# A change to a kernel

A Trainium2 kernel in Tile for eight cores. Each change is traced through the code before it is run; then its result is given, and at the end why.

## The inputs

From the reference program:

~~~python
D_MODEL = 1024
BATCH = 1
SEQ = 512
DEPTH = 1
NSA_HEADS = 8
NSA_KV_GROUPS = 2
NSA_HEAD_DIM = 64
CMP_LEN = 32
CMP_STRIDE = 16
CMP_HIDDEN = 256
SEL_BLOCK = 64
SEL_TOPK = 16
WINDOW = 512
MLA_HEADS = 8
MLA_NOPE = 64
MLA_ROPE = 32
MLA_V = 64
MLA_Q_RANK = 384
MLA_KV_RANK = 256
ROPE_THETA = 10000.0
D_FF = 4 * D_MODEL
Q_BLOCK = 128
EPS = 1e-6
FORCE_BONUS = 1000.0
NSA_HG = NSA_HEADS // NSA_KV_GROUPS
NSA_Q_DIM = NSA_HEADS * NSA_HEAD_DIM
NSA_KV_DIM = NSA_KV_GROUPS * NSA_HEAD_DIM
IN_SPLITS = (NSA_Q_DIM, NSA_KV_DIM, NSA_KV_DIM, NSA_KV_DIM, NSA_KV_DIM, NSA_KV_DIM, NSA_KV_DIM,
             3 * NSA_HEADS, MLA_Q_RANK, MLA_KV_RANK, MLA_ROPE, D_MODEL, D_MODEL)
IN_DIM = sum(IN_SPLITS)
kernel_name = 'hybrid_nsa_mla_gated_block'
_drawn_inputs = setup_float32
def setup_float32(seed: int = 0) -> dict:
    key = jax.random.key(0)
    ks = jax.random.split(key, 24)
    f32 = jnp.float32
    def nrm(k, shape, scale):
        return jax.random.normal(k, (DEPTH,) + shape, f32) * scale
    def gain(k, n):
        return 1.0 + 0.05 * jax.random.normal(k, (DEPTH, n), f32)
    dqk = MLA_NOPE + MLA_ROPE
    return {
        'x': jax.random.normal(ks[0], (BATCH, SEQ, D_MODEL), f32),
        'c': jax.random.normal(ks[1], (BATCH, D_MODEL), f32),
        'w_ada': nrm(ks[2], (D_MODEL, 6 * D_MODEL), 0.5 * D_MODEL ** -0.5),
        'b_ada': nrm(ks[3], (6 * D_MODEL,), 0.01),
        'g_mix': gain(ks[4], D_MODEL),
        'w_in': nrm(ks[5], (D_MODEL, IN_DIM), D_MODEL ** -0.5),
        'pe_ck': nrm(ks[6], (CMP_LEN, NSA_HEAD_DIM), 0.1),
        'w_ck1': nrm(ks[7], (CMP_LEN * NSA_HEAD_DIM, CMP_HIDDEN), (CMP_LEN * NSA_HEAD_DIM) ** -0.5),
        'w_ck2': nrm(ks[8], (CMP_HIDDEN, NSA_HEAD_DIM), CMP_HIDDEN ** -0.5),
        'pe_cv': nrm(ks[9], (CMP_LEN, NSA_HEAD_DIM), 0.1),
        'w_cv1': nrm(ks[10], (CMP_LEN * NSA_HEAD_DIM, CMP_HIDDEN), (CMP_LEN * NSA_HEAD_DIM) ** -0.5),
        'w_cv2': nrm(ks[11], (CMP_HIDDEN, NSA_HEAD_DIM), CMP_HIDDEN ** -0.5),
        'g_cq': gain(ks[12], MLA_Q_RANK),
        'w_uq': nrm(ks[13], (MLA_Q_RANK, MLA_HEADS * dqk), MLA_Q_RANK ** -0.5),
        'g_ckv': gain(ks[14], MLA_KV_RANK),
        'w_uk': nrm(ks[15], (MLA_KV_RANK, MLA_HEADS * MLA_NOPE), MLA_KV_RANK ** -0.5),
        'w_uv': nrm(ks[16], (MLA_KV_RANK, MLA_HEADS * MLA_V), MLA_KV_RANK ** -0.5),
        'w_o_nsa': nrm(ks[17], (NSA_Q_DIM, D_MODEL), NSA_Q_DIM ** -0.5),
        'w_o_mla': nrm(ks[18], (MLA_HEADS * MLA_V, D_MODEL), (MLA_HEADS * MLA_V) ** -0.5),
        'w_out': nrm(ks[19], (D_MODEL, D_MODEL), D_MODEL ** -0.5),
        'g_mlp': gain(ks[20], D_MODEL),
        'w_fc1': nrm(ks[21], (D_MODEL, D_FF), D_MODEL ** -0.5),
        'w_fc2': nrm(ks[22], (D_FF, D_MODEL), D_FF ** -0.5),
        'g_final': 1.0 + 0.05 * jax.random.normal(ks[23], (D_MODEL,), f32),
    }
def setup_float32(seed=0):
    import zlib
    import numpy as np
    out = dict(_drawn_inputs(seed))
    spreads = {}
    factors = {'b_ada': 3.367,
     'g_mix': 4.93,
     'pe_ck': 8.0,
     'w_ck1': 2.674,
     'pe_cv': 6.42,
     'g_cq': 8.0,
     'g_ckv': 8.0,
     'g_mlp': 3.844}
    for name, (base, spread) in spreads.items():
        noise = np.random.default_rng([zlib.crc32(name.encode()), seed]).standard_normal(out[name].shape)
        drawn = base * np.exp(spread * noise) if base else spread * noise
        out[name] = __import__('jax').numpy.asarray(drawn.astype(out[name].dtype))
    for name, factor in factors.items():
        out[name] = (out[name] * factor).astype(out[name].dtype)
    return out
def setup_inputs():
    return {k: jnp.asarray(v).astype(jnp.bfloat16) for k, v in setup_float32(0).items()}
~~~

## The kernel

This version passes the check below. Parts that the changes do not touch are left out, as marked.

~~~python
import numpy as np
from concourse import mybir, bass
RG = [list(range(8))]
ACT = mybir.ActivationFunctionType
ALU = mybir.AluOpType
AX = mybir.AxisListType
BF = mybir.dt.bfloat16
FH = mybir.dt.float16
F32 = mybir.dt.float32
EPS = 1e-6
BIG = 1e30
def input_shard_spec():
    a = ("core_a", "core_b", "hbm")
    b = ("core_b", "hbm")
    return {
        "c": (None, a),
        "w_ada": (None, a, None),
        "w_uq": (None, None, a),
        "w_uk": (None, None, a),
        "w_uv": (None, None, a),
        "w_ck1": (None, b, None),
        "w_cv1": (None, b, None),
# ... lines 23 to 30 left out
C_ONE, C_QM, C_SLOPE, C_VAL = 0, 8, 10, 11
NT = 12
H_MQ, H_BLK, H_FOLD, H_CE = 0, 128, 256, 320
NH = 352
# ... lines 35 to 66 left out
def kernel(tc, ins, outs):
    nc = tc.nc
    V, A, P, T, SP = nc.vector, nc.scalar, nc.gpsimd, nc.tensor, nc.sync
# ... lines 70 to 78 left out
    with tc.sbuf_pool(name="sb", bufs=1) as sb, tc.sbuf_pool(name="rot", bufs=3) as rot, tc.psum_pool(name="ps", bufs=2) as ps:
        def S(shape, dt, name):
            return sb.tile(shape, dt, name=name)
        def PT(tag, shape=(128, 512), dt=F32):
            return ps.tile(list(shape), dt, tag=tag, name=tag)
# ... lines 84 to 91 left out
        i16 = S([128, 128], FH, "i16")
# ... lines 93 to 95 left out
        A.dma_start(out=adaw[:, 0:2048], in_=ins["w_ada"][0][:, 0:2048])
        A.dma_start(out=x_sb[:, 0], in_=x_tok[:, 0])
# ... lines 98 to 104 left out
        AB = S([128, 8, 16], F32, "AB")
        AC = S([128, 8, 32], F32, "AC")
        L = S([128, 8, 512], FH, "L")
        LS = S([128, 8, 4], F32, "LS")
        KX = S([128, 2, 512], FH, "KX")
        VG = S([128, 8, 154], FH, "VG")
        HC = S([128, 8, 4, 31], FH, "HC")
        O = [S([128, 8, 256], BF, f"O{i}") for i in range(2)]
        Y = [S([128, 8, 256], BF, f"Y{i}") for i in range(2)]
        X2 = [S([128, 8, 256], BF, f"X2{i}") for i in range(2)]
        XS = S([128, 8, 4], F32, "XS")
        XF = S([128, 4, 128], BF, "XF")
        RS = [S([128, 8, 128], BF, f"RS{i}") for i in range(4)]
        OT = [S([128, 1024], BF, f"OT{i}") for i in range(4)]
# ... lines 119 to 137 left out
        ) as cc:
            sems = list(cc.sems)
            def exch(dst, src, repeat=None, rearrange=None, sizes=None):
                sm = sems.pop(0)
                inc = cc.remote_dma_broadcast_einops(dst, src, remote_sem=sm, repeat=repeat, rearrange=rearrange, sizes=sizes)
                cc.wait_inc(sm, inc, acquire=[dst])
            AG = "R p f -> S p R f"
            with tc.manual_schedule(engines={mybir.EngineType.PE, mybir.EngineType.Activation, mybir.EngineType.DVE, mybir.EngineType.SP}):
# ... lines 146 to 156 left out
                exch(AB[:], ab_mine[:], repeat=AG)
                def warm(n, src):
                    wp = PT("m")
                    for i in range(n):
                        T.matmul(wp[:], lhsT=adaw[:, 0:128], rhs=src, start=True, stop=True)
# ... lines 162 to 182 left out
                def col(lo, n):
                    return win[:, :, bass.ds(lo, n)]
                def loads(gate, *pairs, eng=SP):
                    for o_, i_ in pairs:
                        d = eng.dma_start(out=o_, in_=i_)
                        tc.add_manual_dep(d.ins, gate.ins.name, mybir.DependencyInfo(mybir.DependencyClass.Sync, mybir.DependencyReason.DATA), reason="loads behind an exchange")
# ... lines 189 to 225 left out
                def sq_act(xi, acc_, n):
                    A.activation(out=xj[:, 0, 0:n], in_=xi, func=ACT.Square, accum_out=acc_)
                def sq_dve(xi, acc_, n):
                    V.scalar_tensor_tensor(out=xj[:, 1, 0:n], in0=xi, scalar=1.0, in1=xi, op0=ALU.mult, op1=ALU.mult, accum_out=acc_)
# ... lines 230 to 240 left out
                def diag_act(o_, sc):
                    A.activation(out=o_, in_=i16[:], func=ACT.Copy, scale=sc)
                def diag_dve(o_, sc):
                    V.tensor_scalar(out=o_, in0=i16[:], scalar1=sc, scalar2=None, op0=ALU.mult)
# ... lines 245 to 247 left out
                def make_h(k):
                    xp_ = PT("ab"[k % 2])
                    for tt in range(4):
                        T.matmul(xp_[:, tt * 128:(tt + 1) * 128], lhsT=x_sb[:, tt, k * 128:(k + 1) * 128], rhs=dx[:, tt], start=True, stop=True)
                    if k % 2 == 0:
                        V.tensor_scalar(out=hT[:, k], in0=xp_[:], scalar1=Amix[:, k:k + 1], scalar2=mod[:, k:k + 1], op0=ALU.mult, op1=ALU.add)
                    else:
                        A.activation(out=hT[:, k], in_=xp_[:], func=ACT.Identity, scale=Amix[:, k:k + 1], bias=mod[:, k:k + 1])
                def proj(pt, w):
                    return [lambda k=k: T.matmul(pt, lhsT=w(k), rhs=hT[:, k], start=(k == 0), stop=(k == 7)) for k in range(8)]
                def run(*lists):
                    n = max(len(l) for l in lists)
                    pos = [0] * len(lists)
                    for i in range(n):
                        for j, l in enumerate(lists):
                            while pos[j] < len(l) and pos[j] * n < (i + 1) * len(l):
                                l[pos[j]]()
                                pos[j] += 1
# ... lines 266 to 281 left out
                A.activation(out=vmine[:, 0:130].rearrange("p (v d) -> p v d", v=2)[:, :, 0:64], in_=zv[:, 0:128].rearrange("p (v d) -> p v d", v=2), func=ACT.Copy)
                A.activation(out=vmine[:, 130:154], in_=zv[:, 128:152], func=ACT.Copy)
                exch(VG[:], vmine[:], repeat=AG)
                A.activation(out=expd[:], in_=phalf[:, 0:1], func=ACT.Exp)
                loads(
# ... lines 287 to 300 left out
                QZ = S([128, 512], FH, "QZ")
                V.tensor_scalar(out=QZ[0:64, :], in0=qk[0:64, :], scalar1=core[0:64, C_QM:C_QM + 1], scalar2=None, op0=ALU.mult)
                V.tensor_scalar(out=QZ[64:128, :], in0=qk[0:64, :], scalar1=core[64:128, C_QM:C_QM + 1], scalar2=None, op0=ALU.mult)
                bj = PT("m")
                T.matmul(bj[:], lhsT=ones16[0:1, :], rhs=jrow[:], start=True, stop=True)
                BJ = S([128, 512], F32, "BJ")
                A.activation(out=BJ[:], in_=bj[:], func=ACT.Copy, scale=core[:, C_SLOPE:C_SLOPE + 1])
                V.scalar_tensor_tensor(out=BJ[:, 384:512], in0=hc[:, H_MQ:H_MQ + 128], scalar=BIG, in1=BJ[:, 384:512], op0=ALU.mult, op1=ALU.add)
                BZ = S([128, 512], F32, "BZ")
                P.memset(BZ[:, 0:384], 0.0)
                P.tensor_scalar(out=BZ[:, 384:512], in0=hc[:, H_MQ:H_MQ + 128], scalar1=BIG, scalar2=None, op0=ALU.mult)
                cmb = S([128, 4, 31], F32, "cmb")
                P.tensor_scalar(out=cmb[:], in0=hc[:, NH:NH + 124].rearrange("p (t c) -> p t c", c=31), scalar1=BIG, scalar2=None, op0=ALU.mult)
                cej = S([128, 31], F32, "cej")
                P.tensor_scalar(out=cej[:], in0=hc[:, H_CE:H_CE + 31], scalar1=core[:, C_SLOPE:C_SLOPE + 1], scalar2=None, op0=ALU.mult)
                P.tensor_tensor(out=cmb[:], in0=cmb[:], in1=cej[:].unsqueeze(1).to_broadcast([128, 4, 31]), op=ALU.add)
                i32 = S([128, 128], F32, "i32")
                P.tensor_copy(out=i32[:], in_=i16[:])
                blk = S([128, 128], F32, "blk")
                P.tensor_copy(out=blk[:], in_=hc[:, H_BLK:H_BLK + 128])
                P.memset(wt[0:64, 0:512], -1.0)
                VM = S([128, 4, 65], FH, "VM")
                P.memset(VM[:, :, 64:65], 1.0)
                VC = S([31, 65], FH, "VC")
                P.memset(VC[:, 64:65], 1.0)
                one24 = S([128, 3, 8], F32, "one24")
                for i in range(3):
# ... lines 328 to 330 left out
                zl = PT("c")
                run(proj(zl[:], lambda k: wl[:, k, :]))
                lat = S([128, 512], FH, "lat")
                sql = S([128, 512], BF, "sql")
                A.activation(out=sql[:], in_=zl[:], func=ACT.Square)
                A.activation(out=lat[:], in_=zl[:], func=ACT.Copy, scale=gvec[:, 0:1])
                ck2 = ins["w_ck2"][0].rearrange("(s p) d -> p s d", p=128)
                cv2 = ins["w_cv2"][0].rearrange("(s p) d -> p s d", p=128)
                def branch(q, k, v, nm, bias, dve_copies, tags="aaaa", qscale=None):
                    st = {}
                    nb = S([128, 4], F32, nm + "nb")
                    js, ps_, pt = {}, {}, {}
                    def smax(qt):
                        n = (qt + 1) * 128
                        s = PT(tags[qt])
                        T.matmul(s[:, 0:n], lhsT=q[:, qt * 128:n], rhs=k(0, n), start=True, stop=True)
                        j = js[qt] = rot.tile([128, 512], F32, tag="j", name="j", bufs=4)
                        V.tensor_tensor_reduce(out=j[:, 0:n], in0=s[:, 0:n], in1=bias[:, 384 - qt * 128:512], scale=1.0, scalar=3.0e38, op0=ALU.add, op1=ALU.min, accum_out=nb[:, qt:qt + 1])
                    def sexp(qt):
                        n = (qt + 1) * 128
                        p = ps_[qt] = rot.tile([128, 512], FH, tag="p", name="p", bufs=4)
                        A.activation(out=p[:, 0:n], in_=js[qt][:, 0:n], func=ACT.Exp, scale=-1.0 if qscale is None else qscale[1][:, qt:qt + 1], bias=nb[:, qt:qt + 1])
                    def sbias(qt):
                        V.tensor_tensor(out=nb[:, qt:qt + 1], in0=nb[:, qt:qt + 1], in1=qscale[0][:, qt:qt + 1], op=ALU.mult)
                    def turn(qt):
                        n = (qt + 1) * 128
                        tp = PT("b", dt=FH)
                        for kt in range(qt + 1):
                            T.transpose(tp[:, kt * 128:(kt + 1) * 128], ps_[qt][:, kt * 128:(kt + 1) * 128], i16[:])
                        t = pt[qt] = rot.tile([128, 512], FH, tag="pt", name="pt", bufs=9)
                        if qt in dve_copies:
                            V.tensor_copy(t[:, 0:n], tp[:, 0:n])
                        else:
                            A.activation(out=t[:, 0:n], in_=tp[:, 0:n], func=ACT.Copy)
                    def pv(qt):
                        if qscale is None:
                            key, i, w = "o", qt, 4
                        else:
                            key, i, w = qt // 2, qt % 2, 2
                        if key not in st:
                            st[key] = PT("c", (128, w, 65))
                        for kt in range(qt + 1):
                            T.matmul(st[key][:, i], lhsT=pt[qt][:, kt * 128:(kt + 1) * 128], rhs=v(kt), start=(kt == 0), stop=(kt == qt))
                    def F(fn):
                        return [lambda i=i: fn(i) for i in range(4)]
                    return F(smax), F(sexp), F(turn), F(pv), F(sbias), st
                def vg(br):
                    return lambda kt: VG[:, bass.ds(pe_group + kt, 1), br * 65:br * 65 + 65].rearrange("p o d -> p (o d)")
                def norm(den, gcol, nm):
                    w = S([128, 4], F32, nm + "rw")
                    V.reciprocal(w[:], den)
                    V.tensor_tensor(out=w[:], in0=w[:], in1=gate[:, :, gcol], op=ALU.mult)
                    return w
                def add_branch(o, w, dst, qts=range(4)):
                    for qt in qts:
                        V.scalar_tensor_tensor(out=dst[:, qt, 0:64], in0=o[:, qt, 0:64], scalar=w[:, qt:qt + 1], in1=acc[:, qt], op0=ALU.mult, op1=ALU.add)
                def bc(w):
                    return w[:].unsqueeze(2).to_broadcast([128, 4, 64])
                QM = S([128, 512], FH, "QM")
                KM = S([128, 512], FH, "KM")
                o_tok = S([128, 4, 128], BF, "o_tok")
                acc = S([128, 4, 64], F32, "acc")
                gate = S([128, 4, 3], F32, "gate")
                s_max, s_exp, s_turn, s_pv, _, s_st = branch(QZ, lambda a, b: KX[:, 0, a:b], vg(0), "s", BJ, ())
                w_max, w_exp, w_turn, w_pv, _, w_st = branch(QZ, lambda a, b: KX[:, 1, a:b], vg(1), "w", BJ, ())
                rq = S([128, 4], F32, "rq")
                rqn = S([128, 4], F32, "rqn")
                m_max, m_exp, m_turn, m_pv, m_bias, m_st = branch(QM, lambda a, b: KM[:, a:b], lambda kt: VM[:, kt], "m", BZ, (0, 1), "aacc", (rq, rqn))
                zc = PT("c", (128, 248))
                zcm = [lambda k=k: T.matmul(zc[:], lhsT=wkc[:, k], rhs=hTf[:, bass.ds(pe_off + k * 512, 496)].rearrange("p (c e) -> p c e", e=16)[:, :, 0:8], start=(k == 0), stop=(k == 7)) for k in range(8)]
                s_max[0]()
                s_exp[0]()
                s_max[1]()
                zcm[0]()
                zcm[1]()
                lsp = PT("m", (128, 4))
                for tt in range(4):
                    T.matmul(lsp[:, tt:tt + 1], lhsT=sql[:, tt * 128:(tt + 1) * 128], rhs=onesb[:], start=True, stop=True)
                ls_mine = S([128, 4], F32, "ls_mine")
                V.tensor_copy(ls_mine[:], lsp[:])
                exch(LS[:], ls_mine[:], repeat=AG)
                exch(L[:], lat[:], repeat=AG)
                kab = S([128, 512], FH, "kab")
                V.tensor_tensor(out=kab[64:96, :], in0=qk[96:128, :], in1=wt[96:128, 1024:1536], op=ALU.mult)
# ... lines 415 to 424 left out
                V.tensor_scalar(out=lsum[:, 0], in0=lsum[:, 0], scalar1=96.0 / 384, scalar2=96.0 * EPS, op0=ALU.mult, op1=ALU.add)
                rk16 = S([128, 4], FH, "rk16")
                P.tensor_tensor(out=rk16[:], in0=lsum[:, 1], in1=mhalf[:, 0:4], op=ALU.pow)
                P.tensor_tensor(out=rq[:], in0=lsum[:, 0], in1=mhalf[:, 0:4], op=ALU.pow)
                P.tensor_scalar(out=rqn[:], in0=rq[:], scalar1=-1.0, scalar2=None, op0=ALU.mult)
                Fk = S([128, 248], FH, "Fk")
                Fv = S([128, 248], FH, "Fv")
                P.memset(Fk[64:128, 247:248], 0.0)
                P.memset(Fv[0:64, 247:248], 0.0)
                g_f = A.activation(out=Fk[0:64, :], in_=zc[0:64, :], func=ACT.Copy)
                A.activation(out=Fv[64:128, :], in_=zc[64:128, :], func=ACT.Copy)
                s_exp[2]()
                s_exp[3]()
# ... lines 438 to 442 left out
                    (w2c[:, 0, :, 64:128], ck2),
                    (w2c[:, 1, :, 0:64], cv2),
                )
                tg = S([128, 2, 512], BF, "tg")
                w_max[0]()
                s_turn[0]()
                w_max[1]()
                w_exp[0]()
                s_turn[1]()
                warm(2, hT[:, 0])
                hidq = PT("m", (128, 2, 2, 32))
                for kv, F in ((0, Fk), (1, Fv)):
                    for h2 in range(2):
                        for a in range(4):
                            T.matmul(hidq[:, kv, h2, 31:32], lhsT=w1c[:, kv, a, h2 * 128:(h2 + 1) * 128], rhs=pe16[:, kv * 4 + a:kv * 4 + a + 1], start=(a == 0), stop=(a == 3))
                        for a in range(4):
                            T.matmul(hidq[:, kv, h2, 0:31], lhsT=w1c[:, kv, a, h2 * 128:(h2 + 1) * 128], rhs=F[:].rearrange("p (c e) -> p c e", e=8)[:, :, 2 * a], start=(a == 0), stop=(a == 3))
                krf = PT("c")
                T.matmul(krf[64:128, :], lhsT=hc[64:128, H_FOLD:H_FOLD + 64], rhs=kab[64:128, :], start=True, stop=True)
                A.activation(out=KM[64:128, :], in_=krf[64:128, :], func=ACT.Copy)
                V.tensor_copy(uq[:, :, 96:112], uq[:, :, 80:96])
                V.tensor_copy(uq[:, :, 112:128], uq[:, :, 64:80])
                hbias = S([128, 4], F32, "hbias")
                V.tensor_copy(hbias[:], hidq[:, :, :, 31].rearrange("p k h -> p (k h)"))
                hpart = S([128, 4, 31], FH, "hpart")
                g_hid = V.tensor_tensor(out=hpart[:], in0=hidq[:, :, :, 0:31].rearrange("p k h c -> p (k h) c"), in1=hbias[:].unsqueeze(2).to_broadcast([128, 4, 31]), op=ALU.add)
                exch(HC[:], hpart[:], repeat="R p v f -> S p R v f")
                gt24 = S([128, 4, 3, 8], F32, "gt24")
                P.tensor_tensor(out=gt24[:].rearrange("p t i h -> p t (i h)"), in0=VG[:, 0:4, 130:154], in1=one24[:].rearrange("p i h -> p (i h)").unsqueeze(1).to_broadcast([128, 4, 24]), op=ALU.mult)
                s_turn[2]()
                w_exp[1]()
                loads(
                    g_hid,
                    (wg[:, :, 0, :], col(pid * 128 + 1976, 128)),
                    (wg[:, :, 1, :], col(pid * 128 + 3000, 128)),
                    (adaw[:, 2048:4096], ins["w_ada"][0][:, 2048:4096]),
                    (adaw[:, 4096:6144], ins["w_ada"][0][:, 4096:6144]),
                    (wo[0:64], ins["w_o_nsa"][0].rearrange("(s p) n -> p s n", p=64)),
                    (wo[64:128], ins["w_o_mla"][0].rearrange("(s p) n -> p s n", p=64)),
                    (xr[:], x_tok[:, :, bass.ds(pid * 128, 128)]),
                    (w1[:, 0:2], w1v[:, 0:2]),
                )
                w_max[2]()
                V.tensor_reduce(out=gate[:].rearrange("p t i -> p (t i)"), in_=gt24[:].rearrange("p t i h -> p (t i) h"), axis=AX.X, op=ALU.add)
                qp, kp = PT("a"), PT("c")
                for s in range(3):
                    T.matmul(qp[:], lhsT=uq[:, s], rhs=L[:, s], start=(s == 0), stop=(s == 2))
                V.tensor_tensor(out=QM[:], in0=qp[:], in1=wt[:, 0:512], op=ALU.mult)
                rkp = PT("m")
                for tt in range(4):
                    T.matmul(rkp[0:64, tt * 128:(tt + 1) * 128], lhsT=rk16[:, tt:tt + 1].to_broadcast([128, 64]), rhs=i16[:], start=True, stop=True)
                rkb = S([64, 512], F32, "rkb")
                A.activation(out=rkb[:], in_=rkp[0:64, :], func=ACT.Copy)
                for s in range(2):
                    T.matmul(kp[0:64, :], lhsT=ukv[:, s, 0:64], rhs=L[:, 3 + s], start=(s == 0), stop=(s == 1))
                V.tensor_tensor(out=KM[0:64, :], in0=kp[0:64, :], in1=rkb[:], op=ALU.mult)
                s_turn[3]()
                w_exp[2]()
                w_max[3]()
                hsum = PT("m", (128, 4, 31))
                for i in range(4):
                    T.matmul(hsum[:].rearrange("p v c -> p (v c)"), lhsT=i16[:], rhs=HC[:, bass.ds(pe_group + i, 1)].rearrange("p o v c -> p (o v c)"), start=(i == 0), stop=(i == 3))
                hth = S([128, 4, 31], FH, "hth")
                A.activation(out=hth[:], in_=hsum[:], func=ACT.Tanh, scale=0.5)
                A.activation(out=gate[:], in_=gate[:], func=ACT.Tanh, scale=0.5)
                P.tensor_scalar(out=gate[:], in0=gate[:], scalar1=0.5, scalar2=0.5, op0=ALU.mult, op1=ALU.add)
                P.tensor_tensor(out=gate[:, 0, 0:1], in0=gate[:, 0, 0:1], in1=core[:, C_VAL:C_VAL + 1], op=ALU.mult)
                w_turn[0]()
                m_max[0]()
                m_max[1]()
                w_exp[3]()
                hid = S([128, 4, 31], FH, "hid")
                V.scalar_tensor_tensor(out=hid[:], in0=hth[:], scalar=1.0, in1=hsum[:], op0=ALU.add, op1=ALU.mult)
                w_turn[1]()
                ckp = PT("m", (128, 2, 64))
                for h2 in range(2):
                    T.matmul(ckp[:, 0, 0:31], lhsT=w2c[:, 0, h2], rhs=hid[:, h2], start=(h2 == 0), stop=(h2 == 1))
                for h2 in range(2):
                    T.matmul(ckp[0:31, 1, :], lhsT=hid[:, 2 + h2], rhs=w2c[:, 1, h2, 0:64], start=(h2 == 0), stop=(h2 == 1))
                m_bias[0]()
                m_exp[0]()
                m_max[2]()
                m_bias[1]()
                m_exp[1]()
                KC = S([128, 31], FH, "KC")
                V.tensor_scalar(out=KC[:], in0=ckp[:, 0, 0:31], scalar1=0.5, scalar2=None, op0=ALU.mult)
                V.tensor_scalar(out=VC[:, 0:64], in0=ckp[0:31, 1, :], scalar1=0.5, scalar2=None, op0=ALU.mult)
                m_max[3]()
                m_bias[2]()
                w_turn[2]()
                m_exp[2]()
                m_bias[3]()
                zg0 = PT("a")
                pg0 = proj(zg0[:], lambda k: wg[:, k, 0])
                zg1 = PT("a")
                pg1 = proj(zg1[:], lambda k: wg[:, k, 1])
                vp = PT("m", (128, 4, 64))
                for tt in range(4):
                    for s in range(2):
                        T.matmul(vp[:, tt], lhsT=L[:, 3 + s, tt * 128:(tt + 1) * 128], rhs=ukv[:, s, 64:128], start=(s == 0), stop=(s == 1))
                run(s_pv)
                V.tensor_tensor(out=VM[:, :, 0:64], in0=vp[:], in1=rk16[:].unsqueeze(2).to_broadcast([128, 4, 64]), op=ALU.mult)
                w_turn[3]()
                m_exp[3]()
                m_turn[0]()
                pg = pg0 + pg1
                def g(n):
                    for _ in range(n):
                        pg.pop(0)()
                g(2)
                cs = PT("m", (128, 4, 31))
                for qt in range(4):
                    T.matmul(cs[:, qt], lhsT=QZ[:, qt * 128:(qt + 1) * 128], rhs=KC[:], start=True, stop=True)
                csm = S([128, 4, 31], F32, "csm")
                V.tensor_tensor(out=csm[:], in0=cs[:], in1=cmb[:], op=ALU.add)
                cnb = S([128, 4], F32, "cnb")
                V.tensor_reduce(out=cnb[:], in_=csm[:], axis=AX.X, op=ALU.min)
                V.tensor_tensor(out=csm[:], in0=cnb[:].unsqueeze(2).to_broadcast([128, 4, 31]), in1=csm[:], op=ALU.subtract)
                m_turn[1]()
                g(1)
                run(w_pv)
                cp = S([128, 4, 31], FH, "cp")
                A.activation(out=cp[:], in_=csm[:], func=ACT.Exp)
                sw = norm(s_st["o"][:, :, 64], 1, "s")
                V.tensor_tensor(out=acc[:], in0=s_st["o"][:, :, 0:64], in1=bc(sw), op=ALU.mult)
                m_turn[2]()
                m_turn[3]()
                ctp = PT("m", (31, 512))
                for qt in range(4):
                    T.matmul(ctp[:, qt * 128:(qt + 1) * 128], lhsT=cp[:, qt], rhs=i16[:], start=True, stop=True)
                cpt = S([31, 512], FH, "cpt")
                A.activation(out=cpt[:], in_=ctp[:], func=ACT.Copy)
                m_pv[0]()
                m_pv[1]()
                g(2)
                co = PT("m", (128, 4, 65))
                for qt in range(4):
                    T.matmul(co[:, qt], lhsT=cpt[:, qt * 128:(qt + 1) * 128], rhs=VC[:], start=True, stop=True)
                ww = norm(w_st["o"][:, :, 64], 2, "w")
                add_branch(w_st["o"], ww, acc)
                m_pv[2]()
                m_pv[3]()
                adap2 = PT("b", (128, 32))
                for b in range(32):
                    T.matmul(adap2[:, b:b + 1], lhsT=adaw[:, (b + 16) * 128:(b + 17) * 128], rhs=ccol[:], start=True, stop=True)
                ac_mine = S([128, 32], F32, "ac_mine")
                mw = S([128, 4], F32, "mrw")
                for hf in range(2):
                    V.reciprocal(mw[:, 2 * hf:2 * hf + 2], m_st[hf][:, :, 64])
                cw = norm(co[:, :, 64], 0, "c")
                for hf in range(2):
                    add_branch(co, cw, o_tok, range(2 * hf, 2 * hf + 2))
                    for i in range(2):
                        A.activation(out=o_tok[:, 2 * hf + i, 64:128], in_=m_st[hf][:, i, 0:64], func=ACT.Copy, scale=mw[:, 2 * hf + i:2 * hf + i + 1])
                    g(2)
                    otp = PT("m", (128, 256), BF)
                    for t2 in range(2):
                        T.transpose(otp[:, t2 * 128:(t2 + 1) * 128], o_tok[:, 2 * hf + t2], ib[:])
                    om = S([128, 256], BF, f"om{hf}")
                    g_o = A.activation(out=om[:], in_=otp[:], func=ACT.Copy)
                    exch(O[hf][:], om[:], repeat=AG)
                    if hf == 0:
                        V.tensor_copy(ac_mine[:], adap2[:])
                        exch(AC[:], ac_mine[:], repeat=AG)
                xrp = PT("m", (128, 512), BF)
                for tt in range(4):
                    T.transpose(xrp[:, tt * 128:(tt + 1) * 128], xr[:, tt], ib[:])
                g(len(pg))
                xrT = S([128, 512], BF, "xrT")
                A.activation(out=xrT[:], in_=xrp[:], func=ACT.Copy)
                A.activation(out=tg[:, 0], in_=zg0[:], func=ACT.Tanh, scale=0.5)
                A.activation(out=tg[:, 1], in_=zg1[:], func=ACT.Tanh, scale=0.5)
                A.activation(out=expd[:], in_=phalf[:, 0:1], func=ACT.Sqrt)
                loads(
                    g_o,
                    (wout[:], ins["w_out"][0].rearrange("(s p) n -> p s n", p=128)),
                    (w1[:, 2:4], w1v[:, 2:4]),
                )
                V.tensor_reduce(out=mod[:, 16:48], in_=AC[:].rearrange("p r c -> p c r"), axis=AX.X, op=ALU.add)
                V.tensor_tensor(out=mod[:, 16:48], in0=mod[:, 16:48], in1=prmT[:, 16:48], op=ALU.add)
                modh = S([128, 24], FH, "modh")
# ... lines 624 to 633 left out
                gfw = S([128, 8, 16], F32, "gfw")
                V.tensor_copy(gfw[:], prmT[:, 104:112].unsqueeze(2).to_broadcast([128, 8, 16]))
                xrA = BJ
                V.tensor_scalar(out=xrA[:], in0=xrT[:], scalar1=Aown[:, 0:1], scalar2=None, op0=ALU.mult)
                y_mine = S([128, 512], BF, "y_mine")
                x2_mine = S([128, 512], BF, "x2_mine")
                hs = [slice(0, 256), slice(256, 512)]
                for hf in range(2):
                    pa, pb = PT("a", (128, 256)), PT("b", (128, 256))
                    for s in range(8):
                        T.matmul(pa[:], lhsT=wo[0:64, s], rhs=O[hf][0:64, s], start=(s == 0), stop=(s == 7))
                        T.matmul(pb[:], lhsT=wo[64:128, s], rhs=O[hf][64:128, s], start=(s == 0), stop=(s == 7))
                    t1 = rot.tile([128, 256], FH, tag="t1", name="t1", bufs=2)
                    t2 = rot.tile([128, 256], FH, tag="t2", name="t2", bufs=2)
                    V.scalar_tensor_tensor(out=t1[:], in0=tg[:, 0, hs[hf]], scalar=1.0, in1=pa[:], op0=ALU.add, op1=ALU.mult)
                    V.scalar_tensor_tensor(out=t2[:], in0=tg[:, 1, hs[hf]], scalar=1.0, in1=pb[:], op0=ALU.add, op1=ALU.mult)
                    g_y = V.tensor_tensor(out=y_mine[:, hs[hf]], in0=t1[:], in1=t2[:], op=ALU.add)
                    exch(Y[hf][:], y_mine[:, hs[hf]], repeat=AG)
                gtr = S([128, 1024], FH, "gtr")
                for i in range(2):
                    gtp = PT("c")
                    for k in range(4):
                        T.matmul(gtp[:, k * 128:(k + 1) * 128], lhsT=modh[:, 16 + 4 * i + k:17 + 4 * i + k].to_broadcast([128, 128]), rhs=i16[:], start=True, stop=True)
                    A.activation(out=gtr[:, 512 * i:512 * i + 512], in_=gtp[:], func=ACT.Copy)
                gF = S([128, 128], F32, "gF")
                gfp = PT("m", (128, 128))
                T.matmul(gfp[:], lhsT=gfw[:].rearrange("p c a -> p (c a)"), rhs=i32[:], start=True, stop=True)
                A.activation(out=gF[:], in_=gfp[:], func=ACT.Copy)
                loads(
                    g_y,
                    (w1[:, 4:6], w1v[:, 4:6]),
                    (w1[:, 6:8], w1v[:, 6:8]),
                )
                warm(3, hT[:, 0])
                x2s = S([128, 512], BF, "x2s")
                sq2 = S([128, 512], BF, "sq2")
                sp2 = PT("m", (128, 4))
                for hf in range(2):
                    xp = PT("a", (128, 256))
                    for s in range(8):
                        T.matmul(xp[:], lhsT=wout[:, s], rhs=Y[hf][:, s], start=(s == 0), stop=(s == 7))
                    V.scalar_tensor_tensor(out=x2s[:, hs[hf]], in0=xp[:], scalar=gtaA[:, 0:1], in1=xrA[:, hs[hf]], op0=ALU.mult, op1=ALU.add)
                    exch(X2[hf][:], x2s[:, hs[hf]], repeat=AG)
                    V.scalar_tensor_tensor(out=x2_mine[:, hs[hf]], in0=xp[:], scalar=gta[:, 0:1], in1=xrT[:, hs[hf]], op0=ALU.mult, op1=ALU.add)
                    A.activation(out=sq2[:, hs[hf]], in_=x2_mine[:, hs[hf]], func=ACT.Square)
                warm(4, hT[:, 0])
                for tt in range(4):
                    T.matmul(sp2[:, tt:tt + 1], lhsT=sq2[:, tt * 128:(tt + 1) * 128], rhs=onesb[:], start=True, stop=True)
                xs_mine = S([128, 4], F32, "xs_mine")
                V.tensor_copy(xs_mine[:], sp2[:])
                exch(XS[:], xs_mine[:], repeat=AG)
                xtp2 = PT("m", (128, 4, 128), BF)
                for tt in range(4):
                    T.transpose(xtp2[:, tt], x2_mine[:, tt * 128:(tt + 1) * 128], ib[:])
                xf_mine = S([128, 4, 128], BF, "xf_mine")
                g_xf = V.tensor_copy(xf_mine[:], xtp2[:])
                exch(XF[:], xf_mine[:], rearrange="R (S a) t e -> S (R a) t e")
                bcp = PT("m", (128, 4))
                for m in range(4):
                    for k in range(8):
                        T.matmul(bcp[:, m:m + 1], lhsT=w1[:, k, m * 128:(m + 1) * 128], rhs=modh[:, k:k + 1], start=(k == 0), stop=(k == 7))
                bcol = S([128, 4], F32, "bcol")
                A.activation(out=bcol[:], in_=bcp[:], func=ACT.Copy)
                loads(
                    g_xf,
# ... lines 699 to 708 left out
                def stats():
                    V.tensor_reduce(out=ms2[:], in_=XS[:].rearrange("p r c -> p c r"), axis=AX.X, op=ALU.add)
                    V.tensor_scalar(out=ms2[:], in0=ms2[:], scalar1=1.0 / 1024, scalar2=EPS, op0=ALU.mult, op1=ALU.add)
                    A.activation(out=std2[:], in_=ms2[:], func=ACT.Sqrt)
                    srp = PT("m")
                    for tt in range(4):
                        T.matmul(srp[:, tt * 128:(tt + 1) * 128], lhsT=std2[:, tt:tt + 1].to_broadcast([128, 128]), rhs=i16[:], start=True, stop=True)
                    A.activation(out=sbc[:], in_=srp[:], func=ACT.Copy)
                    V.reciprocal(rinv[:], ms2[:])
                def fc1_main(hf, m, u):
                    for k in range(8):
                        T.matmul(u[:, hs[hf]], lhsT=w1[:, k, m * 128:(m + 1) * 128], rhs=X2[hf][:, k], start=(k == 0 and hf == 0), stop=(k == 7 and hf == 1), skip_group_check=True)
                def fc1_end(m, u):
                    uv = rot.tile([128, 512], F32, tag="j", name="j", bufs=4)
                    V.scalar_tensor_tensor(out=uv[:], in0=sbc[:], scalar=bcol[:, m:m + 1], in1=u[:], op0=ALU.mult, op1=ALU.add)
                    if m < 3:
                        ur = rot.tile([128, 512], BF, tag="ur", name="ur", bufs=2)
                        A.activation(out=ur[:], in_=uv[:], func=ACT.Relu)
                        A.activation(out=f[:, m], in_=ur[:], func=ACT.Square)
                    else:
                        V.scalar_tensor_tensor(out=f[:, m], in0=uv[:], scalar=0.0, in1=uv[:], op0=ALU.max, op1=ALU.mult)
                parts = {}
                def fc2_mm(tt, h2, fp, ms):
                    for m in ms:
                        T.matmul(fp[:], lhsT=f[:, m, tt * 128:(tt + 1) * 128], rhs=w2[:, m, h2 * 512:(h2 + 1) * 512], start=(m == 0), stop=(m == 3))
                def fc2_close(tt, h2, fp):
                    if h2 == 0:
                        parts[tt] = rot.tile([128, 1024], BF, tag="part", name="part", bufs=4)
                    part = parts[tt]
                    V.scalar_tensor_tensor(out=part[:, h2 * 512:(h2 + 1) * 512], in0=fp[:], scalar=rinv[:, tt:tt + 1], in1=gtr[:, h2 * 512:(h2 + 1) * 512], op0=ALU.mult, op1=ALU.mult)
                    if tt == 3:
                        exch(RS[tt][64 * h2:64 * h2 + 64], part[:, h2 * 512:(h2 + 1) * 512], rearrange="R (S a) (c e) -> S (c a) R e", sizes=dict(e=128, a=16))
                    elif h2 == 1:
                        exch(RS[tt][:], part[:], rearrange="R (S a) (c e) -> S (c a) R e", sizes=dict(e=128, a=16))
                def fc2(tt, h2):
                    fp = PT("cm"[tt % 2])
                    fc2_mm(tt, h2, fp, range(4))
                    fc2_close(tt, h2, fp)
                sms, s3s = {}, {}
                def final_sum(tt):
                    sm = PT("ab"[tt % 2], (128, 128))
                    T.matmul(sm[:], lhsT=ib[:], rhs=XF[:, tt], start=True, stop=False)
                    for r in range(8):
                        T.matmul(sm[:], lhsT=ib[:], rhs=RS[tt][:, r], start=False, stop=(r == 7))
                    j3 = rot.tile([128, 128], F32, tag="j3", name="j3")
                    s3 = rot.tile([128, 1], F32, tag="s3", name="s3", bufs=4)
                    A.activation(out=j3[:], in_=sm[:], func=ACT.Square, accum_out=s3[:])
                    sms[tt], s3s[tt] = sm, s3
                def final_out(tt):
                    s3p = PT("ba"[tt % 2], (128, 1))
                    T.matmul(s3p[:], lhsT=blk[:], rhs=s3s[tt][:], start=True, stop=True)
                    r3 = rot.tile([128, 1], F32, tag="r3", name="r3")
                    A.activation(out=r3[:], in_=s3p[:], func=ACT.Sqrt, scale=1.0 / 1024, bias=epsc[:, 0:1])
                    V.reciprocal(r3[:], r3[:])
                    xo = rot.tile([128, 128], BF, tag="xo", name="xo", bufs=4)
                    V.scalar_tensor_tensor(out=xo[:], in0=sms[tt][:], scalar=r3[:, 0:1], in1=gF[:], op0=ALU.mult, op1=ALU.mult)
                    exch(OT[tt][:], xo[:], repeat="R (c a) e -> S (R a) (c e)", sizes=dict(a=16))
                    SP.dma_start(out=out[tt * 128:(tt + 1) * 128, :], in_=OT[tt][:])
# ... lines 767 to 798 left out
~~~

## The check

Each version is built for the chip and then run in the instruction-level simulator with its race detector on. The run must end, and the outputs must be finite and agree with the reference within bounds. A version can fail by a data race, a semaphore race, a deadlock, NaN or inf, wrong values, a read of memory that it has not written, or a refusal by the build. The simulator fills memory that was never written with NaN and refuses most reads of bytes that still belong to an earlier tile. Tile gives a tile its slot at its first write; tiles of one tag take their slots in the order in which the code first writes them, while other ready work may be reordered; a deadlock over slots is found when the kernel is built. The race detector takes semaphore waits and drains, with what follows from them, as order. Queue order serves between TensorE's matmuls and transposes, except in the row-tile case below; on another engine it does not order a compute instruction's write after an earlier compute instruction's read, whatever the distance. It also counts as data races, when nothing orders them, two engines on one PSUM bank and 32-partition quadrant, reads included; two matmuls from different row tiles of one tiling mode into one bank and quadrant; and two Pool instructions in which different Q7 cores both read or both write the same 16 partitions, the cores being counted from each operand's start partition. A wait on an engine's compute instruction covers its earlier compute instructions. Most reads of SBUF or PSUM bytes last written under another tensor's name are refused, padding included.

## Change 1, to the kernel above

~~~diff
--- before.py
+++ after.py
@@ -392,10 +392,10 @@
                 acc = S([128, 4, 64], F32, "acc")
                 gate = S([128, 4, 3], F32, "gate")
                 s_max, s_exp, s_turn, s_pv, _, s_st = branch(QZ, lambda a, b: KX[:, 0, a:b], vg(0), "s", BJ, ())
-                w_max, w_exp, w_turn, w_pv, _, w_st = branch(QZ, lambda a, b: KX[:, 1, a:b], vg(1), "w", BJ, ())
+                w_max, w_exp, w_turn, w_pv, _, w_st = branch(QZ, lambda a, b: KX[:, 1, a:b], vg(1), "w", BJ, (2, 3))
                 rq = S([128, 4], F32, "rq")
                 rqn = S([128, 4], F32, "rqn")
-                m_max, m_exp, m_turn, m_pv, m_bias, m_st = branch(QM, lambda a, b: KM[:, a:b], lambda kt: VM[:, kt], "m", BZ, (0, 1), "aacc", (rq, rqn))
+                m_max, m_exp, m_turn, m_pv, m_bias, m_st = branch(QM, lambda a, b: KM[:, a:b], lambda kt: VM[:, kt], "m", BZ, (0, 1, 2, 3), "caca", (rq, rqn))
                 zc = PT("c", (128, 248))
                 zcm = [lambda k=k: T.matmul(zc[:], lhsT=wkc[:, k], rhs=hTf[:, bass.ds(pe_off + k * 512, 496)].rearrange("p (c e) -> p c e", e=16)[:, :, 0:8], start=(k == 0), stop=(k == 7)) for k in range(8)]
                 s_max[0]()
@@ -449,7 +449,8 @@
                 w_max[1]()
                 w_exp[0]()
                 s_turn[1]()
-                warm(2, hT[:, 0])
+                w_max[2]()
+                w_exp[1]()
                 hidq = PT("m", (128, 2, 2, 32))
                 for kv, F in ((0, Fk), (1, Fv)):
                     for h2 in range(2):
@@ -469,8 +470,6 @@
                 exch(HC[:], hpart[:], repeat="R p v f -> S p R v f")
                 gt24 = S([128, 4, 3, 8], F32, "gt24")
                 P.tensor_tensor(out=gt24[:].rearrange("p t i h -> p t (i h)"), in0=VG[:, 0:4, 130:154], in1=one24[:].rearrange("p i h -> p (i h)").unsqueeze(1).to_broadcast([128, 4, 24]), op=ALU.mult)
-                s_turn[2]()
-                w_exp[1]()
                 loads(
                     g_hid,
                     (wg[:, :, 0, :], col(pid * 128 + 1976, 128)),
@@ -482,23 +481,24 @@
                     (xr[:], x_tok[:, :, bass.ds(pid * 128, 128)]),
                     (w1[:, 0:2], w1v[:, 0:2]),
                 )
-                w_max[2]()
+                rkp = PT("m")
+                for tt in range(4):
+                    T.matmul(rkp[0:64, tt * 128:(tt + 1) * 128], lhsT=rk16[:, tt:tt + 1].to_broadcast([128, 64]), rhs=i16[:], start=True, stop=True)
+                rkb = S([64, 512], F32, "rkb")
+                A.activation(out=rkb[:], in_=rkp[0:64, :], func=ACT.Copy)
+                w_max[3]()
+                s_turn[2]()
+                w_exp[2]()
                 V.tensor_reduce(out=gate[:].rearrange("p t i -> p (t i)"), in_=gt24[:].rearrange("p t i h -> p (t i) h"), axis=AX.X, op=ALU.add)
                 qp, kp = PT("a"), PT("c")
                 for s in range(3):
                     T.matmul(qp[:], lhsT=uq[:, s], rhs=L[:, s], start=(s == 0), stop=(s == 2))
                 V.tensor_tensor(out=QM[:], in0=qp[:], in1=wt[:, 0:512], op=ALU.mult)
-                rkp = PT("m")
-                for tt in range(4):
-                    T.matmul(rkp[0:64, tt * 128:(tt + 1) * 128], lhsT=rk16[:, tt:tt + 1].to_broadcast([128, 64]), rhs=i16[:], start=True, stop=True)
-                rkb = S([64, 512], F32, "rkb")
-                A.activation(out=rkb[:], in_=rkp[0:64, :], func=ACT.Copy)
                 for s in range(2):
                     T.matmul(kp[0:64, :], lhsT=ukv[:, s, 0:64], rhs=L[:, 3 + s], start=(s == 0), stop=(s == 1))
                 V.tensor_tensor(out=KM[0:64, :], in0=kp[0:64, :], in1=rkb[:], op=ALU.mult)
                 s_turn[3]()
-                w_exp[2]()
-                w_max[3]()
+                w_exp[3]()
                 hsum = PT("m", (128, 4, 31))
                 for i in range(4):
                     T.matmul(hsum[:].rearrange("p v c -> p (v c)"), lhsT=i16[:], rhs=HC[:, bass.ds(pe_group + i, 1)].rearrange("p o v c -> p (o v c)"), start=(i == 0), stop=(i == 3))
@@ -508,12 +508,16 @@
                 P.tensor_scalar(out=gate[:], in0=gate[:], scalar1=0.5, scalar2=0.5, op0=ALU.mult, op1=ALU.add)
                 P.tensor_tensor(out=gate[:, 0, 0:1], in0=gate[:, 0, 0:1], in1=core[:, C_VAL:C_VAL + 1], op=ALU.mult)
                 w_turn[0]()
-                m_max[0]()
-                m_max[1]()
-                w_exp[3]()
+                for qt in range(4):
+                    m_max[qt]()
+                    if qt:
+                        m_bias[qt - 1]()
+                m_bias[3]()
+                w_turn[1]()
+                m_exp[0]()
+                m_exp[1]()
                 hid = S([128, 4, 31], FH, "hid")
                 V.scalar_tensor_tensor(out=hid[:], in0=hth[:], scalar=1.0, in1=hsum[:], op0=ALU.add, op1=ALU.mult)
-                w_turn[1]()
                 ckp = PT("m", (128, 2, 64))
                 for h2 in range(2):
                     T.matmul(ckp[:, 0, 0:31], lhsT=w2c[:, 0, h2], rhs=hid[:, h2], start=(h2 == 0), stop=(h2 == 1))
@@ -521,35 +525,26 @@
                     T.matmul(ckp[0:31, 1, :], lhsT=hid[:, 2 + h2], rhs=w2c[:, 1, h2, 0:64], start=(h2 == 0), stop=(h2 == 1))
                 m_bias[0]()
                 m_exp[0]()
-                m_max[2]()
-                m_bias[1]()
-                m_exp[1]()
+                w_turn[2]()
                 KC = S([128, 31], FH, "KC")
                 V.tensor_scalar(out=KC[:], in0=ckp[:, 0, 0:31], scalar1=0.5, scalar2=None, op0=ALU.mult)
                 V.tensor_scalar(out=VC[:, 0:64], in0=ckp[0:31, 1, :], scalar1=0.5, scalar2=None, op0=ALU.mult)
-                m_max[3]()
-                m_bias[2]()
-                w_turn[2]()
                 m_exp[2]()
-                m_bias[3]()
                 zg0 = PT("a")
                 pg0 = proj(zg0[:], lambda k: wg[:, k, 0])
                 zg1 = PT("a")
                 pg1 = proj(zg1[:], lambda k: wg[:, k, 1])
+                pg = pg0 + pg1
+                def g(n):
+                    for _ in range(n):
+                        pg.pop(0)()
                 vp = PT("m", (128, 4, 64))
                 for tt in range(4):
                     for s in range(2):
                         T.matmul(vp[:, tt], lhsT=L[:, 3 + s, tt * 128:(tt + 1) * 128], rhs=ukv[:, s, 64:128], start=(s == 0), stop=(s == 1))
-                run(s_pv)
                 V.tensor_tensor(out=VM[:, :, 0:64], in0=vp[:], in1=rk16[:].unsqueeze(2).to_broadcast([128, 4, 64]), op=ALU.mult)
                 w_turn[3]()
                 m_exp[3]()
-                m_turn[0]()
-                pg = pg0 + pg1
-                def g(n):
-                    for _ in range(n):
-                        pg.pop(0)()
-                g(2)
                 cs = PT("m", (128, 4, 31))
                 for qt in range(4):
                     T.matmul(cs[:, qt], lhsT=QZ[:, qt * 128:(qt + 1) * 128], rhs=KC[:], start=True, stop=True)
@@ -558,59 +553,65 @@
                 cnb = S([128, 4], F32, "cnb")
                 V.tensor_reduce(out=cnb[:], in_=csm[:], axis=AX.X, op=ALU.min)
                 V.tensor_tensor(out=csm[:], in0=cnb[:].unsqueeze(2).to_broadcast([128, 4, 31]), in1=csm[:], op=ALU.subtract)
+                run(s_pv)
+                m_turn[0]()
+                g(2)
+                sw = norm(s_st["o"][:, :, 64], 1, "s")
+                V.tensor_tensor(out=acc[:], in0=s_st["o"][:, :, 0:64], in1=bc(sw), op=ALU.mult)
                 m_turn[1]()
-                g(1)
+                g(2)
                 run(w_pv)
                 cp = S([128, 4, 31], FH, "cp")
                 A.activation(out=cp[:], in_=csm[:], func=ACT.Exp)
-                sw = norm(s_st["o"][:, :, 64], 1, "s")
-                V.tensor_tensor(out=acc[:], in0=s_st["o"][:, :, 0:64], in1=bc(sw), op=ALU.mult)
                 m_turn[2]()
-                m_turn[3]()
+                g(2)
                 ctp = PT("m", (31, 512))
                 for qt in range(4):
                     T.matmul(ctp[:, qt * 128:(qt + 1) * 128], lhsT=cp[:, qt], rhs=i16[:], start=True, stop=True)
                 cpt = S([31, 512], FH, "cpt")
                 A.activation(out=cpt[:], in_=ctp[:], func=ACT.Copy)
+                ww = norm(w_st["o"][:, :, 64], 2, "w")
+                add_branch(w_st["o"], ww, acc, range(2))
+                m_turn[3]()
                 m_pv[0]()
                 m_pv[1]()
+                add_branch(w_st["o"], ww, acc, range(2, 4))
                 g(2)
-                co = PT("m", (128, 4, 65))
-                for qt in range(4):
-                    T.matmul(co[:, qt], lhsT=cpt[:, qt * 128:(qt + 1) * 128], rhs=VC[:], start=True, stop=True)
-                ww = norm(w_st["o"][:, :, 64], 2, "w")
-                add_branch(w_st["o"], ww, acc)
-                m_pv[2]()
-                m_pv[3]()
                 adap2 = PT("b", (128, 32))
                 for b in range(32):
                     T.matmul(adap2[:, b:b + 1], lhsT=adaw[:, (b + 16) * 128:(b + 17) * 128], rhs=ccol[:], start=True, stop=True)
                 ac_mine = S([128, 32], F32, "ac_mine")
+                A.activation(out=ac_mine[:], in_=adap2[:], func=ACT.Copy)
+                exch(AC[:], ac_mine[:], repeat=AG)
+                co = PT("m", (128, 4, 65))
+                for qt in range(4):
+                    T.matmul(co[:, qt], lhsT=cpt[:, qt * 128:(qt + 1) * 128], rhs=VC[:], start=True, stop=True)
+                m_pv[2]()
+                m_pv[3]()
+                A.activation(out=tg[:, 0], in_=zg0[:], func=ACT.Tanh, scale=0.5)
                 mw = S([128, 4], F32, "mrw")
-                for hf in range(2):
-                    V.reciprocal(mw[:, 2 * hf:2 * hf + 2], m_st[hf][:, :, 64])
+                V.reciprocal(mw[:, 0:2], m_st[0][:, :, 64])
                 cw = norm(co[:, :, 64], 0, "c")
                 for hf in range(2):
+                    if hf == 1:
+                        V.reciprocal(mw[:, 2:4], m_st[1][:, :, 64])
                     add_branch(co, cw, o_tok, range(2 * hf, 2 * hf + 2))
                     for i in range(2):
                         A.activation(out=o_tok[:, 2 * hf + i, 64:128], in_=m_st[hf][:, i, 0:64], func=ACT.Copy, scale=mw[:, 2 * hf + i:2 * hf + i + 1])
-                    g(2)
+                    if hf == 0:
+                        g(3)
                     otp = PT("m", (128, 256), BF)
                     for t2 in range(2):
                         T.transpose(otp[:, t2 * 128:(t2 + 1) * 128], o_tok[:, 2 * hf + t2], ib[:])
                     om = S([128, 256], BF, f"om{hf}")
                     g_o = A.activation(out=om[:], in_=otp[:], func=ACT.Copy)
                     exch(O[hf][:], om[:], repeat=AG)
-                    if hf == 0:
-                        V.tensor_copy(ac_mine[:], adap2[:])
-                        exch(AC[:], ac_mine[:], repeat=AG)
                 xrp = PT("m", (128, 512), BF)
                 for tt in range(4):
                     T.transpose(xrp[:, tt * 128:(tt + 1) * 128], xr[:, tt], ib[:])
                 g(len(pg))
                 xrT = S([128, 512], BF, "xrT")
                 A.activation(out=xrT[:], in_=xrp[:], func=ACT.Copy)
-                A.activation(out=tg[:, 0], in_=zg0[:], func=ACT.Tanh, scale=0.5)
                 A.activation(out=tg[:, 1], in_=zg1[:], func=ACT.Tanh, scale=0.5)
                 A.activation(out=expd[:], in_=phalf[:, 0:1], func=ACT.Sqrt)
                 loads(
~~~

### Trace

1. Hunks in order.
- `branch` calls: w gets `dve_copies` (2, 3). m gets (0, 1, 2, 3) and score tags "caca" in place of "aacc".
- `warm(2, ...)` (one "m" tile) goes; `w_max[2]` and `w_exp[1]` move up.
- `s_turn[2]` and `w_exp[1]` leave their place after `gt24`.
- `rkp`/`rkb` (tag "m"), `w_max[3]`, `s_turn[2]`, `w_exp[2]` move ahead of `qp`; `w_exp[3]` follows `s_turn[3]`.
- A loop issues all `m_max` and `m_bias`, then `m_bias[3]`, `w_turn[1]`, `m_exp[0]`, `m_exp[1]`.
- After `ckp`: unchanged lines `m_bias[0]()`, `m_exp[0]()`, then `w_turn[2]`; the other m calls are removed.
- `pg`/`g` are defined earlier; `run(s_pv)`, `sw`, `acc`, the turns, `adap2`, the AC exchange, `co`, `tg[:, 0]` and `mw` are reordered.

2. Does tag "a"/"c" PSUM rotation (2 slots each) close a cycle? The "a" order is w2, w3, qp, m1, m3, zg0, zg1, pa. `m_max[3]` needs qp, read by `QM` on VectorE earlier. zg0 needs m1 and zg1 needs m3, both read by the loop. The "c" order is zc, krf, kp, m0, m2, s-o, w-o, m_st[0], m_st[1]. m0 needs krf, read by the `KM[64:128]` copy. m2 needs kp, read by `KM[0:64]`. m_st[0] needs s-o, read by `sw` and `acc` before `m_pv[0]`. m_st[1] needs w-o, whose last `add_branch(..., range(2, 4))` stands before `m_pv[2]`. Every release is earlier in the code than its claimant.

3. Tag "m": hidq, rkp, hsum, ckp, vp, cs, ctp, co, otp, otp, xrp. hsum needs hidq (`hbias`, `hpart`). vp needs hsum (`hth`, `hid`). co needs cs (`csm`). The second otp needs co, whose last reader is `add_branch(co, ...)` of hf 1, which that transpose's input needs anyway. No cycle. Tag "b": `adap2` needs `m_turn[2]`'s VectorE copy, already issued.

4. Tag "j", 4 slots: m0..m3 need w0..w3, whose readers `w_exp[0..3]` all stand before the loop. Tag "pt", 9 slots: eight for s and w, `m_turn[0]` the ninth; `m_turn[1]` needs s0, read by `run(s_pv)` before it. Both clear.

5. Tag "p", 4 slots. The write order is now s0 s1 s2 s3 w0 w1 w2 w3 m0 m1 m0' m2 m3: thirteen, because `m_exp[0]` is called twice. w1 needs `s_turn[1]`, w2 `s_turn[2]`, w3 `s_turn[3]`, m0 `w_turn[0]`, m1 `w_turn[1]`: all earlier. Does m0' lock? In strict rotation it needs w2's reader `w_turn[2]`, which is later in the code. That reader is TensorE work whose "b" slot was freed by the `w_turn[0]` copy, already ahead on ScalarE, and its own copy is now on VectorE. Nothing there waits on m0', so ScalarE only waits. m2 against `w_turn[3]` is alike: its copy is on VectorE, and vp and w3 before it do not depend on m2. If a free slot is taken instead, the first m0 tile has no reader and is free. No deadlock either way.

6. What does the second call do to values? `sbias(qt)` is an in-place product: `in0=nb[:, qt:qt + 1], in1=qscale[0][:, qt:qt + 1]`, written back to `nb`. The loop trips: qt=0 issues `m_max[0]`; qt=1 issues `m_max[1]`, `m_bias[0]`; qt=3 issues `m_max[3]`, `m_bias[2]`; then `m_bias[3]`. So nb[:, 0] = min·rq once, and `m_exp[0]` writes a correct p. Then, after `ckp`, `m_bias[0]` makes nb[:, 0] = min·rq·rq, and `m_exp[0]` rebinds `ps_[0]` to a second tile. `m_turn[0]` comes afterwards and transposes that second tile. Columns 1 to 3 are scaled once.

7. Does softmax's shift invariance absorb it? `pv` sums each row of p through the ones column of `VM`, and its output is later divided by that sum (`mw`), so a per-row shift cancels while p stays in range. p is FH (fp16) and the exponent is -j·rq + nb. Its largest term in a row was 0; now it is M − M·rq, with M the row's largest logit.

8. Size of rq: `lsum[:, 0]` is scaled by 96/384 with 96·EPS added, then raised by `mhalf`, evidently the power −0.5, so rq ≈ 1/sqrt(96·mean zl²). `g_mix` carries 4.93, so mean zl² is some 25 to 30, and rq ≈ 0.02. The second product removes nearly all of the maximum subtraction; the exponent peaks near 0.98·M.

9. Size of M: `g_cq` and `g_ckv` carry 8.0, so normalised q and k elements are about 8. Over the 64 nope dimensions a logit has spread about 64·8/sqrt(96) ≈ 52. A row in 0..127 with dozens of visible keys has M around 100. fp16 ends at 65504, which is e to about 11, and fp32 itself ends near e to 88. These rows store inf. Row 0 sees one key: when its logit is well below zero, p underflows to 0 and `V.reciprocal` of the denominator gives inf.

10. Where do the infs go? `T.transpose` and then `pv` carry them: an inf numerator over an inf denominator is NaN (as is an inf meeting a zero in a product). That enters `o_tok[:, 0, 64:128]`, `om0`, the O exchange and the output. The duplicate is on the straight path, so every core meets it.

11. Is there an ordering fault earlier? The second `m_bias[0]` rewrites nb while the first `m_exp[0]` may read it, but nb is a pool tile and the tracked dependency orders the two. `tg[:, 0]` now reads zg0 after four `g(2)` calls, eight matmuls, so the group is closed; three and then five of `pg1` follow. `ac_mine` now comes from a ScalarE copy of PSUM, legal, with its exchange moved alike on all cores. VectorE reading fp16 transposes from PSUM is allowed for any dtype, by the Trainium skill's page "PSUM — Partial Sum Buffer".

12. Weighing: slots, groups and the moved exchange close. The repeated `m_bias[0]`/`m_exp[0]` is certain on every schedule. Merely wrong finite values would need logits below about 11 in every row of the first tile, which the input factors exclude. The forecast is NaN or inf, first as inf in the second p tile of the m branch.

Verdict before the run: it produces NaN or inf (chance of passing: 3 in 100).

### Result

The version produced NaN or inf.

~~~text
concourse.bass_interp.WorkerFailure: Worker process crashed during simulation: 1 (exit code 1), 2 (exit code 1), 3 (exit code 1), 5 (exit code 1), 6 (exit code 1), 7 (exit code 1)
Worker 1 raised bass_rust.NonfiniteError: dt.float32@j_607_set:[[512, 128], [1, 128]]_acted has 487 nonfinite elements, 2.972412109375%
(The other workers' errors are in this exception's `raised`, and on stderr.)
~~~

## Trying a fix

Step 6: `j_607_set` is the fp32 `j` tile, read at n = 128 by the second `m_exp[0]`; 487 of 16384 exponentials (2.97%) are nonfinite, before fp16. The `m_bias[0]()`, `m_exp[0]()` pair left after `ckp` must go; the change's earlier pair stays.

~~~diff
--- before.py
+++ after.py
@@ -524,6 +524,4 @@
                 for h2 in range(2):
                     T.matmul(ckp[0:31, 1, :], lhsT=hid[:, 2 + h2], rhs=w2c[:, 1, h2, 0:64], start=(h2 == 0), stop=(h2 == 1))
-                m_bias[0]()
-                m_exp[0]()
                 w_turn[2]()
                 KC = S([128, 31], FH, "KC")
~~~

Each column of the m branch's `nb` is now multiplied by rq once, so the largest exponent in a row is about 0. Tag "p" falls to twelve tiles, and `m_exp[0..3]` find `w_turn[0..3]` earlier in the code. Slots of "a", "c", "m", "b", "j" and "pt" are unchanged and every release stands before its claimant. Column zg0 is complete after eight `g` matmuls. What remains is a fault hidden behind the early stop, which seems unlikely. Chance of passing: 93 in 100.

The patched version passed the check.

The pass confirms that the pair left behind `ckp` was the fault, and that the slots of the new order close. It does not prove any other hunk alone, nor the path of the infs to the output that step 10 draws, and the patched version was not run on a chip. The patch cures the fault: it adds no order and gives up no part of the change. The printed lines show no second doubled call.

## Why change 1 failed

The deciding rule comes from the code: a multiplication in place is not idempotent. `sbias` reads and writes the same column of `nb`, so it may run once for each `m_max` of that column. The first kernel kept to this with one `m_bias[0]()` and one `m_exp[0]()`, both behind `ckp`. A chip should be harmed too, since it does the same arithmetic and the fp16 tile `p` holds even less; not run.

The trace in hindsight. Step 6 decided it; steps 7 to 9 turned it into an overflow. Step 1 is wrong in one detail: after `ckp` not all the other m calls are removed, for `m_exp[2]()` stays behind `VC` and `m_exp[3]()` behind `w_turn[3]()`; step 5 counts both rightly. Apart from that and the place that step 12 gives, the runs contradict no step. The message gives the nonfinite values as fp32, so the overflow is already in the exponential, before the store into `p`; step 12 placed the first inf one step too late, in the `p` tile itself. It names no call; that it was the second `m_exp[0]()` follows from the code and from the pass of the patched version, which also bears out steps 2 to 4 and the moved lines of step 11. Steps 8 and 9 rested on left-out lines for `mhalf` and on estimated spreads. Step 10's path through transpose and division to the output was not run, because simulation stopped earlier. Only worker 1's error is printed, so the overflow is shown on that worker alone.

To carry over. When calls are gathered into an earlier loop, check that every old call was removed, above all one that updates its operand in place, such as a bias scaled by `sbias`.
